# A change to a kernel

A Trainium2 kernel in raw Bass. Each change is traced through the code before it is run; then its result is given, and at the end why.

## The inputs

From the reference program:

~~~python
D_MODEL = 1024
BATCH = 1
SEQ = 512
DEPTH = 2
CHUNK = 64
N_META = 16
N_A_LAYERS = DEPTH // 2
N_B_LAYERS = DEPTH - N_A_LAYERS
D_RNN = 3 * D_MODEL // 2
N_LRU_BLOCKS = 16
LRU_BLOCK = D_RNN // N_LRU_BLOCKS
LRU_C = 8.0
CONV_A_WIDTH = 4
N_FOX_HEADS = 16
FOX_HEAD_DIM = D_MODEL // N_FOX_HEADS
Q_BLOCK = 128
D_FF = ((8 * D_MODEL // 3 + 255) // 256) * 256
CONV_F_WIDTH = 3
DN_ALPHA = (2 * DEPTH) ** 0.25
DN_BETA = (8 * DEPTH) ** -0.25
LN_EPS = 1e-5
SSD_D_INNER = D_MODEL
SSD_HEADDIM = 64
SSD_HEADS = SSD_D_INNER // SSD_HEADDIM
SSD_GROUPS = 2
SSD_STATE = 128
SSD_CONV = 5
SSD_CHUNK = 128
MLSTM_D = D_MODEL
MLSTM_HEADS = 8
MLSTM_HEADDIM = MLSTM_D // MLSTM_HEADS
MLSTM_CHUNK = 128
GLA_HEADS = 4
GLA_DK = D_MODEL // 2
GLA_DV = D_MODEL
GLA_HEAD_DK = GLA_DK // GLA_HEADS
GLA_HEAD_DV = GLA_DV // GLA_HEADS
GLA_RANK = 16
GLA_TAU = 16.0
GLA_CHUNK = 64
FFN_DIM = 11 * D_MODEL // 4
FFN_CONV = 3
NORM_EPS = 1e-6
SSD_XBC = SSD_D_INNER + 2 * SSD_GROUPS * SSD_STATE
def setup_inputs(seed=0):
    out = dict(first_inputs(seed))
    for name, value in second_inputs(seed + 1).items():
        if name != "x":
            out[name + "_2"] = value
    return out
def setup_inputs(seed=0):
    import zlib
    import numpy as np
    out = dict(_drawn_inputs(seed))
    spreads = {}
    factors = {'a_b_r': 25.186, 'a_b_i': 8.0, 'ab_ig_bias_2': 8.0}
    for name, (base, spread) in spreads.items():
        noise = np.random.default_rng([zlib.crc32(name.encode()), seed]).standard_normal(out[name].shape)
        drawn = base * np.exp(spread * noise) if base else spread * noise
        out[name] = jnp.asarray(drawn.astype(out[name].dtype))
    for name, factor in factors.items():
        out[name] = (out[name] * factor).astype(out[name].dtype)
    return out
~~~

## The kernel

This version passes the check below. Parts that the changes do not touch are left out, as marked.

~~~python
from contextlib import ExitStack
import concourse.bass as bass
from concourse import mybir
import numpy as np
F32 = mybir.dt.float32
ALU = mybir.AluOpType
ACT = mybir.ActivationFunctionType
AXX = mybir.AxisListType.X
ds = bass.ds
P = 128
D = 1024
KD = D // P
META = 16
SEQ = 512
T1 = META + SEQ
T2 = SEQ
# ... lines 17 to 20 left out
NF = DFF // P
# ... lines 22 to 30 left out
for _name, _count in [("lru", 32), ("lru_out", 16), ("ffn0", 68), ("fox_f", 1), ("fox", 32), ("fox_out", 8), ("ffn1", 68),
                      ("ssd_pre", 5), ("ssd", 16), ("mlstm", 32), ("mix_out", 16), ("ffn2", 68),
                      ("gla_pre", 1), ("gla", 24), ("gla_out", 8), ("ffn3", 68)]:
# ... lines 34 to 38 left out
for _name, _count in [("a_conv", 12 * 5), ("a_br", 12), ("a_bi", 12), ("a_lam", 12), ("fox_fb", 1),
                      ("ln1_g", 16), ("ln1_b", 16), ("ln2_g", 16), ("ln2_b", 16), ("norm_g", 64),
                      ("ffn0", 8 * NF), ("ffn1", 8 * NF), ("ffn2", 8 * NF), ("ffn3", 8 * NF),
# ... lines 42 to 47 left out
POS = {pq: n for n, pq in enumerate(PRODUCTS)}
# ... lines 49 to 53 left out
for _name, _up, _ks in [("lru_out", 0, (8, 4)), ("ffn0", 11, (8, 8, 6)), ("fox_out", 0, (8,)), ("ffn1", 11, (8, 8, 6)),
                        ("mix_out", 0, (8, 8)), ("ffn2", 11, (8, 8, 6)), ("gla_out", 0, (8,)), ("ffn3", 11, (8, 8, 6))]:
# ... lines 56 to 77 left out
def build(nc, x_t, units, cols, gate_w2, out):
    ctx = ExitStack()
    with ctx:
# ... lines 81 to 84 left out
        X = sb("residual", [P, KD, T1])
        Z = sb("stream", [P, KD, T1])
        A = sb("acts", [P, NF, T1])
# ... lines 88 to 112 left out
        def ps_tile(bank, T, rows=P):
# ... lines 114 to 118 left out
        def col(name, k=0, rows=P):
            if isinstance(k, int):
                return PAR[0:rows, COLS[name] + k:COLS[name] + k + 1]
            return PAR[0:rows, ds(k + COLS[name], 1)]
# ... lines 123 to 138 left out
        def S(name):
            if name not in sems:
                sems[name] = sem(name)
            return sems[name]
        NORMS = ["lru", "ffn0", "fox", "ffn1", "mixin", "mix", "ffn2in", "ffn2", "glain", "gla", "ffn3in", "ffn3"]
        SUMMED = ["mix", "ffn2", "gla", "ffn3"]
        FFNS = ["ffn0", "ffn1", "ffn2", "ffn3"]
        SUMS = KD // 2
        PER = {"mean": 1, "mu": 1, "ctr": KD, "sc": KD, "sq": KD, "spread_mu": 1, "sqsum": SUMS - 1, "var": 1, "std": 1, "rec": 1, "spread": 1, "x": KD,
               "pad": 1, "tap": 2 * NF, "conv": 2 * NF, "gelu": NF, "act": NF}
        def shared(what, name):
            return S(("ffn_" if what in ("pad", "tap", "conv", "gelu", "act") else "norm_") + what)
        def when(name, what, n):
            order = (FFNS if what in ("pad", "tap", "conv", "gelu", "act") else SUMMED if what == "sqsum" else
                     NORMS)
            return shared(what, name), n + PER[what] * order.index(name) + (what in ("conv", "act"))
# ... lines 155 to 160 stand in the diff
            return NORM_MU[:, 0:T // 4]
        def roots(T):
            return NORM_R[:, 0:T // 4]
        def root_banks(name):
            return 2 if name == "ffn0" else 4
        def spread_roots(name, T):
            return PS[:, root_banks(name):root_banks(name) + 4, 0:T // 4]
        def by_quarter(ap):
            return ap.rearrange("p (g t) -> p g t", g=4)
        def at_k(name, what):
            return shared(what, name), lambda k: when(name, what, k + 1)[1]
        q_tb, q_sb, q_st = scratch(5296, 8, 4, HALF), scratch(13744, 8, 4, P), scratch(17840, 8, HALF)
        q_product = S("quad_product")
        q_weight = S("quad_weight")
        q_moving = S("quad_moving")
        q_copied = S("quad_copied")
        q_added = S("quad_added")
        def combo(chunk, n, h):
            if chunk == CHUNKS["lru_out"]:
                return A[:, 12 + 2 * (n - 1):14 + 2 * (n - 1), :].rearrange("p a (b t) -> p (a b) t", b=2)[:, 0:h, :]
# ... lines 181 to 189 left out
        def product_done(i, b, p, q, before=0):
            return i * 14 + (14 * (b + 1 - before) + POS[p, q] + 1)
        def weight_ready(i, b, n, q):
            if isinstance(i, int) and b + i == BODIES["gla_out"]:
                return 8 * (b + i) + GLA_OUT_SUMS.index((n, q)) + 1
            return i * 8 + (8 * b + 4 * q + n)
        def copy_done(i, b, n, q, before=0):
            return i * 8 + (8 * (b + 1 - before) + 2 * (n - 1) + q + 1)
        def add_done(i, b, what, q, before=0):
            return i * 6 + (6 * (b + 1 - before) + 2 * ("11", "22", "12").index(what) + q + 1)
        def moving_ready(chunk, n):
            return 4 * chunk + n
        def out_of(name):
            return {"lru": "lru_out", "fox": "fox_out", "mix": "mix_out", "gla": "gla_out"}.get(name, name)
        def z_ready(name, k):
            last = CHUNK_LAST[CHUNKS[out_of(name)] + {"lru": 1, "fox": 0, "mix": 1, "gla": 0}.get(name, 3)]
            return add_done(0, last - 1 + k // 4, "12", (k // 2) % 2)
        def slot_left(u):
            plain = 0
            for name, first in UNITS.items():
# ... lines 210 to 221 left out
                if name == "gla" and first + 1 <= u < end:
# ... lines 223 to 241 left out
                plain += 0 if name in BODIES or name == "fox" else 4 if name == "mlstm" else 2 if name == "gla" else end - first
# ... lines 243 to 248 left out
        for name, count in [("lru", 48), ("lru_out", 0), ("ffn0", 0), ("fox_f", 1), ("fox", 0), ("fox_out", 0), ("ffn1", 0),
                            ("ssd_pre", 5), ("ssd", 16), ("mlstm", 4), ("mix_out", 0), ("ffn2", 0),
                            ("gla_pre", 1), ("gla", 2), ("gla_out", 0), ("ffn3", 0)]:
# ... lines 252 to 254 left out
        CH = [(P * q, P) for q in range(SEQ // P)] + [(SEQ, META)]
# ... lines 256 to 261 left out
        fx_ptb = A[:, 8:13, :].rearrange("p n t -> p (n t)")[:, 0:20 * P].rearrange("p (m a b) -> p m a b", m=4, a=5)
# ... lines 263 to 272 left out
        def fx_done(Q, p):
            return 7 * Q + FX_ORDER.index(p) + 1
        def fx_summed(Q, what):
            return 3 * Q + ("11", "22", "12").index(what) + 1
# ... lines 277 to 280 left out
        def apart(pe):
            pe.sem_inc(S("pe_steps"), 1)
# ... lines 283 to 290 left out
        def fox_pe(pe, unit, buffer_free, gemm, gemm_tokens, h, quads):
            def product(i, q, p):
# ... lines 293 to 329 left out
                for k in range(4):
                    if Q == 0 and p in (1, 2):
                        pe.wait_ge(*when("ffn0", "x", (k if p == 1 else 4 + k) + 1))
# ... lines 333 to 335 left out
            def turn_values(i):
                pe.wait_ge(fx_kept, fx_state(2 * i + 1, 4))
                pe.wait_ge(fx_added, fx_summed(2 * i + 1, "12"))
                for kb, (ks, kn) in enumerate(CH):
# ... lines 340 to 347 left out
            def scores(m):
# ... lines 349 to 361 left out
                else:
                    rows = lambda hh: slice(32 * hh, 32 * hh + META)
# ... lines 364 to 367 left out
                    for hh in range(2):
                        mm = nc.tensor.matmul(PSF[rows(hh), base + SEQ:base + T1], MASK_ID[0:META, 0:META], MASK_ADD[0:META, 0:META],
# ... lines 370 to 408 left out
            for m in range(FX_STEPS):
# ... lines 410 to 416 left out
                elif m % NS in (0, 3):
# ... lines 418 to 420 left out
                    quads(0, BODIES["fox_out"], UNITS["fox_out"], KD // 2, T1, CHUNKS["fox_out"], lambda k, t, e: A[:, k, t:e],
# ... lines 422 to 424 left out
        def fox_act(act, c, full):
            def keep(i, q, p):
                Q, scale = 2 * i + q, 1.0 if q else 0.125
                n = (1, 6, 7, 4).index(p) + 1
# ... lines 429 to 443 left out
            def values(i):
                act.wait_ge(fx_turned, i + 1)
                nc.scalar.activation(fx_v[i % 2][0:META, 4, :], PS[0:META, 7, 0:P], ACT.Copy)
# ... lines 447 to 459 left out
            nc.scalar.activation(sv(fx_x[0:16, :], T1), ps_tile(2 * (TILES["fox_f"] % 4), T1, 16), ACT.Identity,
                                 bias=col("fox_fb", 0, 16)).then_inc(tile_free, 1)
# ... lines 462 to 487 left out
        def fox_dve(dve, c):
            v = nc.vector
            c(v.memset(NORM_MU[:, :], 1.0))
            for q in range(2):
                for hh, r0 in enumerate(FX_GATES):
# ... lines 493 to 499 left out
            dve.wait_ge(*when("ffn0", "x", KD))
            first, second = lambda a, z: X[:, 0:4, a:z], lambda a, z: X[:, 4:8, a:z]
# ... lines 502 to 554 left out
            def turned(m):
# ... lines 556 to 561 left out
                v.tensor_copy(fx_ptb[0:META, at:at + 2, 4, 0:META], PS[0:META, m % 2, 64:P].rearrange("p (h c) -> p h c", h=2)[:, :, 0:META])
                whole = PS[:, m % 2, :].rearrange("p (a b) -> p a b", b=P)[:, :, 0:64].rearrange("p a (h c) -> p h a c", h=2)
                v.tensor_copy(fx_ptb[:, at:at + 2, 0:4, 0:META], whole[:, :, :, 0:META]).then_inc(S("fx_pt"), 1)
            def output(i, ch):
# ... lines 566 to 569 left out
                v.tensor_tensor(A[:, i, qs:qs + qn], PS[:, 2 + (5 * i + ch) % 2, 0:qn], fx_sg[i % 2][:, qs:qs + qn], ALU.mult).then_inc(S("fx_out"), 1)
# ... lines 571 to 630 left out
        SD_PICK = A[:, :, :].rearrange("p n t -> p (n t)")[0:48, 16 * T1:16 * T1 + 2048].rearrange("p (h c) -> p h c", h=16)
        row_g, row_m = (A[0:48, q, 0:T2] for q in (20, 21))
# ... lines 633 to 654 left out
        def ssd_pe(pe, unit, buffer_free, gemm, gemm_tokens, h):
# ... lines 656 to 658 left out
            for k in range(KD):
                pe.wait_ge(*when("mixin", "x", k + 1))
# ... lines 661 to 676 left out
            def turn_x(k):
# ... lines 678 to 682 left out
                for j in range(NC4):
                    mm = nc.tensor.transpose(PS[:, 7 - k % 2, P * j:P * j + P], A[:, k, P * j:P * j + P], ID[:, :])
# ... lines 685 to 827 left out
        def ssd_act(act, c, full):
# ... lines 829 to 839 left out
            def silu(q):
# ... lines 841 to 844 left out
                else:
                    a.activation(A[:, q - 4, 0:T2], sd_y[:, q % 2, :], ACT.Silu).then_inc(S("sd_xs"), 1)
            def silu_z(k):
                full("ssd", 0, 0, 8 + k)
                a.activation(A[:, 8 + k, 0:T2], PS[:, (TILES["ssd"] + 8 + k) % 2, :], ACT.Silu).then_inc(tile_free, 1)
# ... lines 850 to 885 left out
            def square(k):
                act.wait_ge(S("sd_out"), k + 1)
                a.activation(sd_sq[k], A[:, k, 0:T2], ACT.Square).then_inc(S("sd_sq"), 1)
# ... lines 889 to 920 left out
        def ssd_dve(dve, c, log1p_of_exp):
# ... lines 922 to 1018 left out
            def output(p):
                dve.wait_ge(S("sd_y"), 2 * p + 2)
                y = A[:, p, 0:T2]
                c(v.scalar_tensor_tensor(out=y, in0=y, scalar=col("d_skip", p), in1=PS[:, 6 + p % 2, :], op0=ALU.mult, op1=ALU.add))
                dve.wait_ge(tile_free, BUFS + TILES["ssd"] + 8 + p + 1)
                v.tensor_tensor(y, y, A[:, 8 + p, 0:T2], ALU.mult).then_inc(S("sd_out"), 1)
# ... lines 1025 to 1033 left out
        def ssd_norm(dve, c):
            v = nc.vector
            for g in range(2):
                dve.wait_ge(S("sd_std"), g + 1)
                c(v.reciprocal(sd_rms[:, g, :], sd_rms[:, g, :]))
                for k in range(4 * g, 4 * g + 4):
                    v.scalar_tensor_tensor(out=A[:, k, 0:T2], in0=A[:, k, 0:T2], scalar=col("ssd_norm", k), in1=sd_rms[:, g, :],
                                           op0=ALU.mult, op1=ALU.mult).then_inc(S("sd_norm"), 1)
        def ssd_pool(pool, c):
            g_ = nc.gpsimd
            pool.wait_ge(q_added, z_ready("ffn1", KD - 1))
# ... lines 1045 to 1068 left out
        def ml_qk_done(i, p):
            return i * 7 + (ML_ORDER.index(p) + 1)
        def ml_vo_done(i, p):
            return i * 7 + (VO_PRODUCT + VO_ORDER.index(p) + 1)
        def ml_qk_sum(i, what):
            return i * 3 + (("11", "22", "12").index(what) + 1)
        def ml_vo_sum(i, what):
            return i * 3 + (VO_ADDED + ("11", "22", "12").index(what) + 1)
# ... lines 1077 to 1083 left out
        def mlstm_out(act, i):
            act.wait_ge(S("ml_ot"), i)
            nc.scalar.activation(A[:, i + 7, 0:T2], PS[:, 6, :], ACT.Copy, scale=col("mlstm_norm", i - 1)).then_inc(S("ml_out"), 1)
# ... lines 1087 to 1224 left out
        def mlstm_act(act, c, full):
# ... lines 1226 to 1228 left out
            def keep_qk(i, p, first):
# ... lines 1230 to 1235 left out
                a.activation(kept(0, ML_ORDER.index(p) + 1 if p == 1 else ML_ORDER.index(p), ML_H), ml_bank(2, p), ACT.Copy,
                             scale=ML_SCALE if p == 7 else 1.0).then_inc(ml_qk_kept, 1)
            def keep_vo(i, p):
# ... lines 1239 to 1243 left out
                a.activation(kept(1, ML_ORDER.index(p) + 1 if p == 1 else ML_ORDER.index(p), ML_H), ml_bank(0, p), ACT.Copy).then_inc(ml_vo_kept, 1)
# ... lines 1245 to 1295 left out
        def mlstm_dve(dve, c, projection_blocks):
            v = nc.vector
            v.memset(ml_v[:, :, P:P + 1], 1.0).then_inc(S("ml_ones"), 1)
            def moving_blocks():
                lower, upper = lambda a, z: Z[:, 0:4, a:z], lambda a, z: Z[:, 4:8, a:z]
# ... lines 1301 to 1424 left out
        GC = 64
        NG = T2 // GC
        GLA_HEADS = 4
# ... lines 1428 to 1430 left out
        gl_kt, gl_dec, gl_st = scratch(9216, 2, NC4, P), scratch(10240, 2, NG), scratch(10256, 2, NG, 256)
# ... lines 1432 to 1435 left out
        GSTEPS = [[(0, q, q + 1) for q in range(NG - 1)], [(1, q, q - 1) for q in range(NG - 1, 0, -1)]]
# ... lines 1437 to 1445 left out
        gq_tb = A[:, 8:16, :].rearrange("p n t -> p (n t)")[:, 0:16 * GQ_H].rearrange("p (n k t) -> p n k t", n=4, k=4)
        gq_sb = A[:, 16:20, :].rearrange("p n t -> p (n t)")[:, 0:2048].rearrange("p (n k c) -> p n k c", n=4, k=4)
        gr_sb = MIXB[:, :].rearrange("p (n k c) -> p n k c", n=4, k=4)
        gq_st = A[:, 20:22, :].rearrange("p n t -> p (n t)")[:, 0:3 * GQ_H].rearrange("p (n t) -> p n t", n=3)
        def gr_st(n):
            return (NORM_MU[:, 0:GQ_H], NORM_MU[:, GQ_H:2 * GQ_H], NORM_R[:, 0:GQ_H])[n]
        def gq_done(g, p):
            return 7 * (GQ_FIRST + g) + GQ_ORDER.index(p) + 1
# ... lines 1454 to 1457 left out
        def gq_sum(g, what):
            return 3 * (GQ_FIRST + g) + ("11", "22", "12").index(what) + 1
        def gr_done(n, p):
            return 7 * (GR_FIRST + n) + GQ_ORDER.index(p) + 1
# ... lines 1462 to 1465 left out
        def gr_sum(n, what):
            return 3 * (GR_FIRST + n) + ("11", "22", "12").index(what) + 1
# ... lines 1468 to 1471 left out
        def gla_turn_bank(n, a):
            return (2 if n < GLA_HEADS - 1 else 6) + a
        def gla_turn(pe, n):
            pe.wait_ge(S("gl_y"), n + 1)
            pe.wait_ge(S("gl_lx"), min(2 * n + 4, 2 * GLA_HEADS))
            for a in range(2):
                for j in range(NC4):
                    mm = nc.tensor.transpose(PS[:, gla_turn_bank(n, a), P * j:P * j + P], gl_y[:, j, P * a:P * a + P], ID[:, :])
                mm.then_inc(S("gl_yt"), 1)
        def gla_pe(pe, unit, buffer_free, gemm, gemm_tokens, h):
            pe.wait_ge(tile_free, BUFS + TILES["gla_pre"])
            s = unit(UNITS["gla_pre"], 0, 0, 0)
            gemm(TILES["gla_pre"] % 2, [(s, 0, KD)], h, T2, 0, 48, ready=lambda k: when("glain", "x", k + 1)).then_inc(tile_full, 1)
            def tile(t):
                buffer_free("gla", 0, 0, t, 2)
                s = unit(UNITS["gla"], 0, 0, t)
                gemm((TILES["gla"] + t) % 2, [(s, 0, KD)], h, T2).then_inc(tile_full, 1)
            def operands(p, sums, u):
                if p == 1:
                    s = unit(UNITS["gla"], 0, 0, u)
                    return lambda k: W[:, s, k, :], lambda k: h(k)[:, 0:GQ_H]
                if p == 2:
                    s = unit(UNITS["gla"], 0, 0, u)
                    return lambda k: W[:, s, 4 + k, :], lambda k: h(4 + k)[:, 0:GQ_H]
                if p == 4:
                    s = unit(UNITS["gla"], 0, 0, u + 1)
# ... lines 1498 to 1508 left out
            def quad_waits(g, p):
                if p == 1:
                    if g == 0:
                        pe.wait_ge(tile_free, BUFS + TILES["gla"] + 2)
# ... lines 1513 to 1557 left out
            for n in range(GLA_HEADS):
# ... lines 1559 to 1576 left out
                for d in range(2):
                    for ch in range(NG):
# ... lines 1579 to 1581 left out
                if n + 1 < GLA_HEADS:
# ... lines 1583 to 1585 left out
                pe.wait_ge(S("gl_out"), 2 * n + 1)
                pe.wait_ge(gq_kept, gq_kept_at(2 * n, 4))
                pe.wait_ge(gq_added, gq_sum(2 * n, "12"))
                between = {3: (6,), 7: (7,), 10: (4, 5), 13: (3,)} if n + 1 < GLA_HEADS else {}
                for q, (d, ch, to) in enumerate(GSTEPS):
# ... lines 1591 to 1598 left out
                for ch in range(NG):
                    nc.tensor.matmul(PS[gl_rows(ch), 4 + ch // 2, 0:256], gl_att[gl_rows(ch), 0, ch // 2, :], gl_v[gl_rows(ch), ch // 2, :],
                                     start=True, stop=True)
                for ch in range(NG):
                    into = [d for d in range(2) if (ch > 0 if d == 0 else ch < NG - 1)]
# ... lines 1604 to 1606 left out
                    if ch % 2 == 1:
                        mm.then_inc(S("gl_o"), 1)
            pe.wait_ge(S("gl_out"), 4 + 1)
        def gla_act(act, c, full):
# ... lines 1611 to 1614 left out
            bank = lambda j: (TILES["gla"] + j) % 2
            GL_SCALE = float(P) ** -0.5
            def keep(g, p):
                n, m = g // 2, (1, 6, 7, 4).index(p)
# ... lines 1619 to 1627 left out
            def keep_gate(n, p):
                m = (1, 6, 7, 4).index(p)
# ... lines 1630 to 1636 left out
            def finish(n):
                for a in range(2):
                    act.wait_ge(S("gl_yt"), 2 * n + a + 1)
                    a_.activation(A[:, 2 * n + a, 0:T2], PS[:, gla_turn_bank(n, a), :], ACT.Copy, scale=col("gla_norm", 2 * n + a)).then_inc(S("gl_out"), 1)
            full("gla", 0, 0, 0)
            a_.activation(gl_q, PS[:, bank(0), :], ACT.Copy, scale=GL_SCALE).then_inc(tile_free, 1)
            full("gla", 0, 0, 1)
            a_.activation(gl_k, PS[:, bank(1), :], ACT.Copy).then_inc(tile_free, 1)
            for n in range(GLA_HEADS):
                act.wait_ge(S("gl_lg"), n + 1)
                for d in range(2):
                    a_.activation(gl_x[:, d, :], PS[:, 2 + d, :], ACT.Identity, bias=col("gate_b", n + 4 * d)).then_inc(S("gl_lx"), 1)
# ... lines 1649 to 1674 left out
                if n + 1 < GLA_HEADS:
                    for p in (1, 6, 7, 4):
                        keep(2 * n + 1, p)
                for j in range(NC4):
                    act.wait_ge(S("gl_o"), NC4 * n + j + 1)
# ... lines 1680 to 1682 left out
            finish(GLA_HEADS - 1)
        def gla_dve(dve, c):
# ... lines 1685 to 1696 left out
            dve.wait_ge(*when("glain", "x", KD))
            lower, upper = lambda a, z: Z[:, 0:4, a:z], lambda a, z: Z[:, 4:8, a:z]
# ... lines 1699 to 1722 left out
            for n in range(GLA_HEADS):
# ... lines 1724 to 1727 left out
                if n + 1 < GLA_HEADS:
# ... lines 1729 to 1736 left out
                for d in range(2):
# ... lines 1738 to 1742 left out
                    v.tensor_tensor(chunks(gl_ke[:, d, :]), chunks(gl_ki[:, d, :]), gl_dec[:, d, :].rearrange("p (a b) -> p a b", b=1).to_broadcast([P, NG, GC]),
# ... lines 1744 to 1752 left out
                if n + 1 < GLA_HEADS:
                    add(2 * n + 1, 2)
                for q, (d, ch, to) in enumerate(GSTEPS):
# ... lines 1756 to 1764 left out
                    if n + 1 < GLA_HEADS and q in (10, 13):
# ... lines 1766 to 1772 left out
        def gla_pool(pool):
            g_ = nc.gpsimd
            def weights(sums, u, counter, at, free):
                u += UNITS["gla"]
# ... lines 1777 to 1795 left out
            for n in range(GLA_HEADS):
                weights(gq_sb, 6 * n + 2, gq_weight, gq_weighed(2 * n, 0), quad_free(2 * n - 1))
                weights(gr_sb, 6 * n + 4, gr_weight, gr_weighed(n, 0), gate_free(n - 1))
                if n + 1 < GLA_HEADS:
                    weights(gq_sb, 6 * n + 6, gq_weight, gq_weighed(2 * n + 1, 0), quad_free(2 * n))
        @block.sync
        def _(sp):
            sp.dma_start(W[:, 0, :, :], units[0]).then_inc(w_full[0], 16)
            for q in range(4):
                sp.dma_start(X[:, 2 * q:2 * q + 2, :], x_t[:, 2 * q:2 * q + 2, :]).then_inc(x_loaded[q], 16)
# ... lines 1806 to 1813 left out
            for k in range(0, KD, 2):
                sp.wait_ge(*when("ffn3", "x", k + 2))
                sp.dma_start(out[:, k:k + 2, :], X[:, k:k + 2, META:T1]).then_inc(out_done, 16)
            sp.wait_ge(out_done, 16 * KD // 2)
        @block.tensor
        def _(pe):
# ... lines 1820 to 1829 left out
            def gemm(bank, slots, rhs, T, m0=0, m1=P, last=True, ready=None):
                for slot, first, count in slots:
                    s = slot if isinstance(slot, int) else slot()
                    for b, t, n in parts(T):
                        for q in range(count):
                            k = first + q
                            if ready and b == 0:
                                pe.wait_ge(*ready(k))
# ... lines 1838 to 1850 left out
            def x1(k):
                return X[:, k, :]
            def h2(k):
                return Z[:, k, 0:T2]
            def bank4(n):
                return 2 * (n % 4)
            def quads(i, b, u0, h, T, chunk, src, ready=None, products=PRODUCTS):
                H = T // 2
                for p, q in products:
# ... lines 1860 to 1892 left out
                    for k in range(h):
                        if ready and q == 0 and p in (1, 2):
                            pe.wait_ge(*ready(k + (h if p == 2 else 0)))
# ... lines 1896 to 1898 left out
            def down(name, u0, b, chunk, T):
                for c, count in enumerate(KS[name]):
                    if name == "lru_out" and c == 1:
                        pe.wait_ge(S("lru_act"), 12 + 1)
                    moving = lambda k, t, e, c=c: A[:, KD * c + k, t:e]
# ... lines 1904 to 1913 left out
                    if name == "gla_out":
                        quads(0, b, u0, count // 2, T, chunk, moving, products=PRODUCTS[:2])
                        gla_turn(pe, GLA_HEADS - 1)
                        pe.wait_ge(S("gl_out"), 8 + 1)
# ... lines 1918 to 1925 left out
            def norm(name, T, centred, summed=False):
                n = T // 4
                def spread(quarters):
                    for g in range(4):
                        mm = nc.tensor.matmul(spread_roots(name, T)[:, g, :], ONES[32 * g:32 * g + 1, :], quarters[32 * g:32 * g + 1, :],
                                              start=True, stop=True)
                    return mm
                if centred:
                    pe.wait_ge(tile_free, BUFS + {"lru": TILES["ffn0"], "ffn0": TILES["fox_f"], "fox": TILES["ffn1"], "ffn1": TILES["ssd_pre"]}[name])
                    for k in range(KD):
                        pe.wait_ge(q_added, z_ready(name, k))
                        for g in range(4):
                            mm = nc.tensor.matmul(mean_squares(T)[32 * g:32 * g + 32], MEANW[:, 0, 0:32], Z[:, k, n * g:n * g + n],
                                                  start=(k == 0), stop=(k == KD - 1), skip_group_check=True)
                    mm.then_inc(shared("mean", name), 1)
                    pe.wait_ge(*when(name, "mu", 1))
                    spread(means(T)).then_inc(shared("spread_mu", name), 1)
                def squares_of(k, tile):
                    for g in range(4):
                        mm = nc.tensor.matmul(mean_squares(T)[32 * g:32 * g + 32], MEANW[:, 0, 0:32], tile[:, n * g:n * g + n],
                                              start=(k == 0), stop=(k == KD - 1), skip_group_check=True)
                    return mm
                if summed:
# ... lines 1949 to 1955 stand in the diff
                pe.wait_ge(*when(name, "rec", 1))
                spread(roots(T)).then_inc(shared("spread", name), 1)
            def ffn(n, T, h, before):
                name = f"ffn{n}"
                normed = lambda k: when(before, "x", k + 1)
                pe.wait_ge(tile_free, BUFS + TILES[name])
                with pe.Fori(0, NF // 2) as i:
                    quads(i, BODIES[name], UNITS[name], KD // 2, T, CHUNKS[name], lambda k, t, e: h(k)[:, t:e], ready=normed)
                down(name, UNITS[name] + 2 * NF, BODIES[name] + NF // 2, CHUNKS[name] + 1, T)
            credit(pe, "ml_bcast")
            pe.sem_inc(q_product, 14)
            pe.wait_ge(consts_ready, 1)
            rc = scratch(1600, 3, T1)
            with pe.Fori(0, 4) as i:
                def lru_tile(j, slot, fn):
                    buffer_free("lru", i, 12, j, 4)
                    fn(bank4(j)).then_inc(tile_full, 1)
                def dense_tile(j, u):
                    s = unit(0, i, 8, u)
                    here = (lambda k: (x_loaded[k // 2], 16)) if j == 0 else None
                    lru_tile(j, s, lambda bank: gemm(bank, [(s, 0, KD)], x1, T1, ready=here))
# ... lines 1977 to 1980 left out
                for g in range(2):
                    s = unit(0, i, 8, 4 + g)
                    at = 4 + 3 * g
                    def piece(o, k, b, t, n, first=False):
                        (r0, r1), (c0, c1) = LRU_CROSSED.get((o, k), ((0, P), (0, P)))
                        return nc.tensor.matmul(PS[c0:c1, bank4(at + o) + b, 0:n], W[r0:r1, s, LRU_PIECES.index((o, k)), c0:c1],
# ... lines 1987 to 2012 left out
            norm("ffn1", T1, True)
            norm("mixin", T2, False)
# ... lines 2015 to 2017 left out
            norm("mix", T2, False, summed=True)
            norm("ffn2in", T2, False)
            ffn(2, T2, h2, "ffn2in")
            norm("ffn2", T2, False, summed=True)
            norm("glain", T2, False)
            gla_pe(pe, unit, buffer_free, gemm, gemm_tokens, h2)
            projection("gla_out", T2)
            norm("gla", T2, False, summed=True)
            norm("ffn3in", T2, False)
            ffn(3, T2, h2, "ffn3in")
            norm("ffn3", T2, False, summed=True)
        @block.scalar
        def _(act):
            c = Chain(act, s_act)
            credit(act, "ml_out")
            act.sem_inc(tile_free, BUFS)
            act.sem_inc(q_copied, 8)
# ... lines 2035 to 2062 left out
                        body(0, b)
                        body(1, b)
                        continue
                    with act.Fori(0, 2) as i:
                        body(i, b + 2 * c)
            def project(name, T):
                down(name, BODIES[name], T)
                squares(name, T)
            def squares(name, T):
                if T == T2:
                    norm_of = {"mix_out": "mix", "gla_out": "gla"}.get(name, name)
                    for k in range(KD):
                        act.wait_ge(q_added, z_ready(norm_of, k))
                        nc.scalar.activation(scratch(SQ_AT, KD, T2)[:, k, :], Z[:, k, 0:T2], ACT.Square).then_inc(shared("sq", norm_of), 1)
            def norm(name, T, src, centred, ready, ready_n, eps):
                if centred:
                    act.wait_ge(*when(name, "mean", 1))
# ... lines 2080 to 2088 stand in the diff
                    for k in range(KD):
                        act.wait_ge(*when(name, "sc", k + 1))
                        nc.scalar.activation(X[:, k, :], Z[:, k, :], ACT.Identity, bias=bias_col(name, k)).then_inc(shared("x", name), 1)
            def bias_col(name, k):
                return {"lru": col("ln1_b", k), "ffn0": col("ln2_b", k), "fox": col("ln1_b", 8 + k), "ffn1": col("ln2_b", 8 + k)}[name]
            def ffn(n, T):
                name = f"ffn{n}"
                off, H, b = 2 if T == T1 else 1, T // 2, BODIES[f"ffn{n}"]
                xp, y, g = scratch(0, 4, 532), scratch(2128, 4, T1), scratch(4240, 2, T1)
                par = COLS[name]
                nc.scalar.activation(SMALL[:, 110 + n:111 + n], SMALL[:, 182:183], ACT.Gelu_apprx_tanh)
                def tap(i, j):
                    w0 = 16 * i + (par + 8 * (j // 2) + 4 * (j % 2))
                    w = lambda k: PAR[:, w0 + k:w0 + k + 1] if isinstance(w0, int) else PAR[:, ds(w0 + k, 1)]
                    nc.scalar.activation(y[:, j, 0:T], xp[:, j, 0:T], ACT.Identity, bias=w(3), scale=w(0)).then_inc(shared("tap", name), 1)
                def convolved(i):
                    copies(i, b, T, (2, 3))
                    act.wait_ge(*when(name, "act", i * 2))
                    for q in range(2):
                        act.wait_ge(q_product, product_done(i, b, 4, q))
                        act.wait_ge(*when(name, "conv", i * 4))
# ... lines 2110 to 2116 left out
                def gelu(i):
                    for q in range(2):
                        act.wait_ge(*when(name, "conv", i * 4 + (q + 1)))
                        nc.scalar.activation(g[:, q, 0:T], y[:, 2 * q, 0:T], ACT.Gelu_apprx_tanh).then_inc(shared("gelu", name), 1)
                copies(0, b, T, (1,))
                act.wait_ge(*when(name, "pad", 1))
# ... lines 2123 to 2137 left out
            with act.Fori(0, 4) as i:
# ... lines 2139 to 2152 left out
                for g, dst, b in ((0, r, "a_br"), (1, ig, "a_bi")):
                    for j in range(3):
                        full("lru", i, 12, 4 + 3 * g + j)
                        nc.scalar.activation(sv(dst[:, j, :], T1), ps_tile(2 * ((4 + 3 * g + j) % 4), T1), ACT.Sigmoid,
                                             bias=col(b, i * 3 + j)).then_inc(tile_free, 1)
# ... lines 2158 to 2168 left out
            z_src = lambda k: Z[:, k, :]
# ... lines 2170 to 2176 left out
            norm("ffn1", T1, z_src, True, *at_k("ffn1", "ctr"), 180)
            x2 = lambda k: X[:, k, META:T1]
            norm("mixin", T2, x2, False, *at_k("ffn1", "x"), 181)
# ... lines 2180 to 2182 left out
            norm("mix", T2, None, False, None, None, 181)
            norm("ffn2in", T2, x2, False, *at_k("mix", "x"), 181)
            ffn(2, T2)
            norm("ffn2", T2, None, False, None, None, 181)
            norm("glain", T2, x2, False, *at_k("ffn2", "x"), 181)
            gla_act(act, c, full)
            project("gla_out", T2)
            norm("gla", T2, None, False, None, None, 181)
            norm("ffn3in", T2, x2, False, *at_k("gla", "x"), 181)
            ffn(3, T2)
            norm("ffn3", T2, None, False, None, None, 181)
        @block.vector
        def _(dve):
            c = Chain(dve, s_dve)
            v = nc.vector
            dve.sem_inc(q_added, 6)
            credit(dve, "lru_act", "fx_out", "gl_out", "ffn_conv", "ffn_act")
# ... lines 2200 to 2225 left out
            def acts_of(c):
                return lambda k0, k1, a, z: A[:, KD * c + k0:KD * c + k1, a:z]
            def down(name, T):
                H, chunk = T // 2, CHUNKS[name] + (name in FFNS)
                b = BODIES[name] + (NF // 2 if name in FFNS else 0)
                for part in range(len(KS[name])):
# ... lines 2232 to 2235 left out
                    def body(i):
                        if part > 0:
                            dve.wait_ge(q_added, add_done(i, b + 2 * (part - 1), "12", 1))
                        for what, p, n in (("11", 2, 1), ("21", 4, 4), ("22", 5, 3), ("12", 3, 2)):
                            for q in range(2):
                                m, t = 2 * q + (what[0] == "2"), H * (what[1] == "2")
                                z, x, add = Z[:, i * 4 + m, t:t + H], X[:, i * 4 + m, t:t + H], kept(q, n, H)
# ... lines 2243 to 2271 left out
            def projected(name, T, ready):
                for c in range(len(KS[name])):
                    dve.wait_ge(*ready[c])
# ... lines 2275 to 2277 left out
            def ln(name, g, k0):
                dve.wait_ge(*when(name, "spread_mu", 1))
                for k in range(KD):
                    dve.wait_ge(q_added, z_ready(name, k))
                    v.tensor_tensor(by_quarter(Z[:, k, :]), by_quarter(Z[:, k, :]), spread_roots(name, T1), ALU.subtract).then_inc(shared("ctr", name), 1)
                reciprocal_roots(name, T1)
                for k in range(KD):
                    dve.wait_ge(*when(name, "ctr", k + 1))
                    v.scalar_tensor_tensor(out=by_quarter(Z[:, k, :]), in0=by_quarter(Z[:, k, :]), scalar=col(g, k0 + k),
                                           in1=spread_roots(name, T1), op0=ALU.mult, op1=ALU.mult).then_inc(shared("sc", name), 1)
            def reciprocal_roots(name, T):
                dve.wait_ge(*when(name, "std", 1))
                v.reciprocal(roots(T), roots(T)).then_inc(shared("rec", name), 1)
                dve.wait_ge(*when(name, "spread", 1))
            def rms_in(name, g, into=None):
                reciprocal_roots(name, T2)
                for k in range(KD):
                    v.scalar_tensor_tensor(out=by_quarter(Z[:, k, 0:T2]), in0=by_quarter(X[:, k, META:T1]), scalar=col("norm_g", g * 8 + k),
                                           in1=spread_roots(name, T2), op0=ALU.mult, op1=ALU.mult).then_inc(shared("x", name), 1)
                    if into is not None and k == KD // 2 - 1:
                        dve.wait_ge(*when(name, "x", KD // 2))
                        moving(CHUNKS[into], 1, KD // 2, lambda k0, k1, a, z: Z[:, k0:k1, a:z], T2 // 2, T2)
                if into is not None:
                    dve.wait_ge(*when(name, "x", KD))
                    for m in range(2, 5):
# ... lines 2303 to 2312 stand in the diff
                off, H, b, chunk = 2 if T == T1 else 1, T // 2, BODIES[f"ffn{n}"], CHUNKS[f"ffn{n}"]
                xp, y, g = scratch(0, 4, 532), scratch(2128, 4, T1), scratch(4240, 2, T1)
                par = COLS[name]
                c(v.memset(xp[:, :, 0:2], 0.0))
                v.memset(xp[:, :, T + off:T + 2] if T == T2 else xp[:, :, 0:2], 0.0).then_inc(shared("pad", name), 1)
                if T == T1:
                    for m in range(1, 5):
                        dve.wait_ge(*when(before, "x", KD // 2 if m == 1 else KD))
                        moving(chunk, m, KD // 2, lambda k0, k1, a, z: X[:, k0:k1, a:z], H, T)
                def body(i):
                    for what, p, keep in (("11", 2, 1), ("22", 5, 3), ("12", 3, 2)):
                        for q in range(2):
                            dve.wait_ge(q_product, product_done(i, b, p, q))
                            dve.wait_ge(q_copied, copy_done(i, b, keep, q))
                            row, at = {"11": (2 * q + 1, off), "22": (2 * q, off + H), "12": (2 * q + 1, off + H)}[what]
                            v.tensor_tensor(xp[:, row, at:at + H], kept(q, keep, H), quad_bank(q, p, H), ALU.add).then_inc(q_added, 1)
                    def conv(j, order):
                        dve.wait_ge(*when(name, "tap", i * 4 + order))
# ... lines 2331 to 2333 left out
                        v.scalar_tensor_tensor(out=y[:, j, 0:T], in0=xp[:, j, 2:2 + T], scalar=PAR[:, ds(w0 + 2, 1)],
                                               in1=y[:, j, 0:T], op0=ALU.mult, op1=ALU.add).then_inc(shared("conv", name), 1)
# ... lines 2336 to 2339 left out
                    for q in range(2):
                        dve.wait_ge(*when(name, "gelu", i * 2 + (q + 1)))
                        dve.wait_ge(*when(name, "conv", i * 4 + (q + 3)))
                        v.tensor_tensor(A[:, i * 2 + q, 0:T], g[:, q, 0:T], y[:, 2 * q + 1, 0:T], ALU.mult).then_inc(shared("act", name), 1)
# ... lines 2344 to 2347 left out
                dve.wait_ge(*when(name, "act", KD))
# ... lines 2349 to 2351 left out
                dve.wait_ge(*when(name, "act", NF))
# ... lines 2353 to 2378 left out
            def lru_scan(i):
# ... lines 2380 to 2389 left out
                for j in range(3):
                    dve.wait_ge(tile_free, i * 12 + (BUFS + 10 + j))
                    v.tensor_tensor(A[:, i * 3 + j, :], gg[:, j, :], r[:, j, :], ALU.mult).then_inc(S("lru_act"), 1)
# ... lines 2393 to 2396 left out
            c.end(3)
            lru_conv(3)
            dve.wait_ge(S("lru_act"), 9 + 1)
            for n in range(1, 5):
                moving(CHUNKS["lru_out"], n, 4, acts_of(0), T1 // 2, T1)
            lru_scan(3)
            dve.wait_ge(S("lru_act"), 12 + 1)
            for n in range(1, 5):
                moving(CHUNKS["lru_out"] + 1, n, 2, acts_of(1), T1 // 2, T1)
            down("lru_out", T1)
            ln("lru", "ln1_g", 0)
            ffn(0, T1, "lru")
            ln("ffn0", "ln2_g", 0)
            fox_dve(dve, c)
            dve.wait_ge(*when("ffn0", "x", KD))
            projected("fox_out", T1, [(S("fx_out"), 5 * KD + 1)])
# ... lines 2413 to 2418 stand in the diff
            mlstm_dve(dve, c, lambda: [moving(CHUNKS["mix_out"], n, KD // 2, acts_of(0), T2 // 2, T2) for n in range(1, 5)])
            down("mix_out", T2)
            rms_out("mix", 1)
            rms_in("ffn2in", 2, "ffn2")
            ffn(2, T2, "ffn2in")
            rms_out("ffn2", 3)
            rms_in("glain", 4)
            gla_dve(dve, c)
            projected("gla_out", T2, [(S("gl_out"), 8 + 1)])
            rms_out("gla", 5)
            rms_in("ffn3in", 6, "ffn3")
            ffn(3, T2, "ffn3in")
            rms_out("ffn3", 7)
        @block.gpsimd
        def _(pool):
            c = Chain(pool, s_pool)
            g = nc.gpsimd
            c(g.memset(ONES[:, :], 1.0))
            for q, n in enumerate((D, 512, 256)):
# ... lines 2438 to 2446 left out
            def weights(i, b, u0, h):
# ... lines 2448 to 2452 left out
                    row = lambda r, half: W[:, slots[2 * q + r], half * h:half * h + h, :]
                    s = lambda n: weight(q, n)[:, 0:h, :]
                    if n == 1:
                        pool.wait_ge(q_product, product_done(i, b, 5, q, before=1))
                        g.tensor_tensor(s(1), row(1, 0), row(1, 1), ALU.add).then_inc(q_weight, 1)
                    if n == 2:
                        pool.wait_ge(q_product, product_done(i, b, 6, q, before=1))
                        pool.wait_ge(q_weight, weight_ready(i, b, 1, q))
                        g.tensor_tensor(s(2), s(1), row(0, 0), ALU.subtract).then_inc(q_weight, 1)
                    if n == 3:
                        pool.wait_ge(q_product, product_done(i, b, 7, q, before=1))
                        g.tensor_tensor(s(3), row(0, 0), row(1, 0), ALU.subtract).then_inc(q_weight, 1)
                    if n == 4:
                        pool.wait_ge(q_product, product_done(i, b, 3, q, before=1))
                        pool.wait_ge(q_weight, weight_ready(i, b, 2, q))
                        g.tensor_tensor(s(4), row(0, 1), s(2), ALU.subtract).then_inc(q_weight, 1)
# ... lines 2469 to 2475 stand in the diff
                    loaded_rows(q)
                    for n in range(1, 5):
                        combination(n, q)
            def down(name):
                b, u0 = BODIES[name], UNITS[name]
                if name in FFNS:
                    pool.wait_ge(*when(*{"ffn0": ("lru", "ctr", KD), "ffn1": ("fox", "ctr", KD), "ffn2": ("mix", "x", KD), "ffn3": ("gla", "x", KD)}[name]))
                    with pool.Fori(0, NF // 2) as i:
                        weights(i, b, u0, KD // 2)
                    b, u0 = b + NF // 2, u0 + 2 * NF
                for part, count in enumerate(KS[name]):
                    if name == "gla_out":
                        weights(0, b, u0, count // 2)
                        weights(1, b, u0, count // 2)
                        continue
                    with pool.Fori(0, 2) as i:
                        weights(i, b + 2 * part, u0 + KD * part, count // 2)
            def sums(name, what, src):
                for k in range(1, SUMS):
                    pool.wait_ge(*when(name, what, k + 1))
                    if k > 1:
# ... lines 2497 to 2502 stand in the diff
            fox_pool(pool)
            down("fox_out")
            down("ffn1")
            ssd_pool(pool, c)
# ... lines 2507 to 2520 stand in the diff
def _layout(inputs):
    f = {k: np.asarray(v) for k, v in inputs.items()}
    units = np.zeros((N_UNITS, P, KD, P), np.float32)
    at = [0]
    def put(w, c0, n=P, into=0):
        t = _unit_cols(w, c0, n)
        for k in range(0, t.shape[1], KD):
            q = min(KD, t.shape[1] - k)
            units[at[0], :, 0:q, into:into + n] = t[:, k:k + q]
            at[0] += 1
    def at_phase(name):
        assert at[0] == UNITS[name], (name, at[0], UNITS[name])
    def put_out(w):
        for k in range(0, w.shape[0], KD * P):
            for m in range(KD):
                put(w[k:k + KD * P], m * P)
# ... lines 2537 to 2543 left out
    for g in range(4):
# ... lines 2545 to 2547 left out
        for w in (f["a_w_r"][0], f["a_w_i"][0]):
# ... lines 2549 to 2551 left out
            for q, (o, k) in enumerate(LRU_PIECES):
# ... lines 2553 to 2569 left out
    put_ffn("ffn1", f["f_w_in"][1], f["f_w_out"][1])
# ... lines 2571 to 2591 left out
    put_ffn("ffn2", f["ffn_w_up_2"][0], f["ffn_w_down_2"][0])
# ... lines 2593 to 2596 left out
    at_phase("gla")
# ... lines 2598 to 2605 left out
    put_ffn("ffn3", f["ffn_w_up_2"][1], f["ffn_w_down_2"][1])
# ... lines 2607 to 2623 left out
    vec("norm_g", f["norm_g_2"])
    for n, (w, b) in enumerate(((f["f_conv_w"][0], f["f_conv_b"][0]), (f["f_conv_w"][1], f["f_conv_b"][1]),
# ... lines 2626 to 2654 left out
~~~

## The check

Each version is built for the chip and then run in the instruction-level simulator with its race detector on. The run must end, and the outputs must be finite and agree with the reference within bounds. A version can fail by a data race, a semaphore race, a deadlock, NaN or inf, wrong values, a read of memory that it has not written, or a refusal by the build. The simulator fills memory that was never written with NaN and refuses most reads of bytes that still belong to an earlier tile. The race detector takes semaphore waits and drains, with what follows from them, as order. Queue order serves between TensorE's matmuls and transposes, except in the row-tile case below; on another engine it does not order a compute instruction's write after an earlier compute instruction's read, whatever the distance. It also counts as data races, when nothing orders them, two engines on one PSUM bank and 32-partition quadrant, reads included; two matmuls from different row tiles of one tiling mode into one bank and quadrant; and two Pool instructions in which different Q7 cores both read or both write the same 16 partitions, the cores being counted from each operand's start partition. A wait on an engine's compute instruction covers its earlier compute instructions. Most reads of SBUF or PSUM bytes last written under another tensor's name are refused, padding included.

## Change 1, to the kernel above

~~~diff
--- before.py
+++ after.py
@@ -155,6 +155,17 @@
         def credit(eng, *names):
             for name in names:
                 eng.sem_inc(S(name), 1)
+        OWN_TILES = KD - 3
+        def pool_added(name, n):
+            return S("norm_pool"), (KD - OWN_TILES) * SUMMED.index(name) + n
+        def pool_scaled(name, n):
+            return mixin_squared((KD - OWN_TILES) * SUMMED.index(name) + n + OWN_SQUARES)
+        OWN_SQUARES = KD // 2
+        def mixin_squared(n):
+            return shared("sc", "mixin"), KD * (NORMS.index("ffn1") + 1) + n
+        MIXIN_SQUARES = (0, 4, 1, 5, 2, 6, 3, 7)
+        ADDED_TO = {"ffn2in": "mix", "glain": "ffn2", "ffn3in": "gla"}
+        ADDED_SQUARES = (5, 6, 0, 7, 1, 2, 3, 4)
         def mean_squares(T):
             return PS[:, 1, 0:T // 4]
         def means(T):
@@ -1949,7 +1960,13 @@
                     pe.wait_ge(tile_free, BUFS + {"mix": TILES["ffn2"], "ffn2": TILES["gla_pre"], "gla": TILES["ffn3"], "ffn3": TILES["end"]}[name])
                     pe.wait_ge(*when(name, "sqsum", SUMS - 1))
                     squares_of(0, NORM_MU[:, 0:T])
-                for k in range(SUMS if summed else 0, KD):
+                for n_th, k in enumerate(MIXIN_SQUARES if name == "mixin" else ()):
+                    pe.wait_ge(*(mixin_squared(k + 1) if k < OWN_SQUARES else when(name, "sq", k - OWN_SQUARES + 1)))
+                    mm = squares_of(n_th, A[:, k, 0:T])
+                for n_th, k in enumerate(ADDED_SQUARES if name in ADDED_TO else ()):
+                    pe.wait_ge(*when(name, "sq", n_th + 1))
+                    mm = squares_of(n_th, A[:, k, 0:T])
+                for k in range(SUMS if summed else 0, KD if name not in ADDED_TO and name != "mixin" else 0):
                     pe.wait_ge(*when(name, "sq", k + 1))
                     mm = squares_of(k, scratch(SQ_AT, KD, T2)[:, k, :] if summed else A[:, k, 0:T])
                 mm.then_inc(shared("var", name), 1)
@@ -2080,9 +2097,14 @@
                     nc.scalar.activation(means(T), mean_squares(T), ACT.Copy).then_inc(shared("mu", name), 1)
                 spare = 96 + NORMS.index(name)
                 nc.scalar.activation(SMALL[:, spare:spare + 1], SMALL[:, eps:eps + 1], ACT.Sqrt)
-                for k in range(KD if ready else 0):
-                    act.wait_ge(ready, ready_n(k))
+                for k in (ADDED_SQUARES if name in ADDED_TO else range(OWN_SQUARES, KD) if name == "mixin" else range(KD if ready else 0)):
+                    if name in ADDED_TO and k >= OWN_TILES:
+                        act.wait_ge(*pool_added(ADDED_TO[name], k - OWN_TILES + 1))
+                    else:
+                        act.wait_ge(ready, ready_n(k))
                     nc.scalar.activation(A[:, k, 0:T], src(k), ACT.Square).then_inc(shared("sq", name), 1)
+                if name == "mixin":
+                    act.sem_inc(shared("sq", name), OWN_SQUARES)
                 act.wait_ge(*when(name, "var", 1))
                 nc.scalar.activation(roots(T), mean_squares(T), ACT.Sqrt, bias=SMALL[:, eps:eps + 1]).then_inc(shared("std", name), 1)
                 if centred:
@@ -2303,10 +2325,16 @@
                         moving(CHUNKS[into], m, KD // 2, lambda k0, k1, a, z: Z[:, k0:k1, a:z], T2 // 2, T2)
             def rms_out(name, g):
                 reciprocal_roots(name, T2)
-                for k in range(KD):
+                for k in range(OWN_TILES, KD):
+                    v.scalar_tensor_tensor(out=by_quarter(Z[:, k, 0:T2]), in0=by_quarter(Z[:, k, 0:T2]), scalar=col("norm_g", g * 8 + k),
+                                           in1=spread_roots(name, T2), op0=ALU.mult, op1=ALU.mult).then_inc(shared("sc", name), 1)
+                for k in range(OWN_TILES):
                     c(v.scalar_tensor_tensor(out=by_quarter(Z[:, k, 0:T2]), in0=by_quarter(Z[:, k, 0:T2]), scalar=col("norm_g", g * 8 + k),
                                              in1=spread_roots(name, T2), op0=ALU.mult, op1=ALU.mult))
                     v.tensor_tensor(X[:, k, META:T1], X[:, k, META:T1], Z[:, k, 0:T2], ALU.add).then_inc(shared("x", name), 1)
+                dve.wait_ge(*when(name, "x", OWN_TILES))
+                dve.wait_ge(*pool_added(name, KD - OWN_TILES))
+                dve.sem_inc(shared("x", name), KD - OWN_TILES)
                 dve.wait_ge(*when(name, "x", KD))
             def ffn(n, T, before):
                 name = f"ffn{n}"
@@ -2413,6 +2441,9 @@
             ln("fox", "ln1_g", 8)
             ffn(1, T1, "fox")
             ln("ffn1", "ln2_g", 8)
+            for k in range(OWN_SQUARES):
+                dve.wait_ge(*when("ffn1", "x", k + 1))
+                v.tensor_tensor(A[:, k, 0:T2], X[:, k, META:T1], X[:, k, META:T1], ALU.mult).then_inc(mixin_squared(0)[0], 1)
             dve.wait_ge(*when("ffn1", "x", KD))
             rms_in("mixin", 0)
             ssd_dve(dve, c, log1p_of_exp)
@@ -2469,7 +2500,10 @@
                 if isinstance(i, int) and b + i == BODIES["gla_out"]:
                     loaded_rows(0)
                     loaded_rows(1)
+                    pool.wait_ge(S("gl_o"), GLA_HEADS * NG // 2)
                     for n, q in GLA_OUT_SUMS:
+                        if (n, q) == (1, 1):
+                            pool.wait_ge(S("gl_yt"), 2 * GLA_HEADS)
                         combination(n, q)
                     return
                 for q in range(2):
@@ -2497,6 +2531,10 @@
                         pool.wait_ge(*when(name, what + "sum", k - 1))
                     T = src(0).shape[-1]
                     g.tensor_tensor(NORM_MU[:, 0:T], src(0) if k == 1 else NORM_MU[:, 0:T], src(k), ALU.add).then_inc(shared(what + "sum", name), 1)
+            def rms_out(name):
+                for k in range(OWN_TILES, KD):
+                    pool.wait_ge(*pool_scaled(name, k - OWN_TILES + 1))
+                    g.tensor_tensor(X[:, k, META:T1], X[:, k, META:T1], Z[:, k, 0:T2], ALU.add).then_inc(S("norm_pool"), 1)
             sq = lambda k: scratch(SQ_AT, KD, T2)[:, k, :]
             down("lru_out")
             down("ffn0")
@@ -2507,14 +2545,17 @@
             mlstm_pool(pool, c)
             down("mix_out")
             sums("mix", "sq", sq)
+            rms_out("mix")
             down("ffn2")
             sums("ffn2", "sq", sq)
+            rms_out("ffn2")
             gla_pool(pool)
-            pool.wait_ge(S("gl_out"), 8 + 1)
             down("gla_out")
             sums("gla", "sq", sq)
+            rms_out("gla")
             down("ffn3")
             sums("ffn3", "sq", sq)
+            rms_out("ffn3")
 def _unit_cols(w, c0, n=P):
     k = w.shape[0] // P
     return w[:, c0:c0 + n].reshape(k, P, n).transpose(1, 0, 2)
~~~

### Trace

1. The hunks in order.
 - Helpers: `OWN_TILES` is 5 and `OWN_SQUARES` is 4. `norm_pool` is a new semaphore, `norm_sc` gains counts, and two orders of squares are added.
 - PE norm: the order and waits of the bank 1 sums for `mixin` and the three `ADDED_TO` norms.
 - ACT norm: squares into `A[:, k, 0:T2]` in a new order. `mixin` does only k = 4..7, then `act.sem_inc(shared("sq", name), OWN_SQUARES)`.
 - DVE `rms_out`: tiles 5..7 are scaled only and tiles 0..4 stay whole, then two waits and a `sem_inc` of 3 on `norm_x`.
 - DVE before `rms_in("mixin")`: squares of tiles 0..3 into A.
 - Pool `weights` for `gla_out`: waits on `gl_o` and `gl_yt` replace the `gl_out` wait.
 - Pool `rms_out`: `X += Z` for tiles 5..7, called after each `sums`.

2. `norm_sc` counts. The four centred norms (`lru`, `ffn0`, `fox`, `ffn1`) give 8 each, 32 in all. `mixin_squared(n)` is 8*(3+1)+n = 32+n, and the four DVE squares bring 33..36. `pool_scaled("mix", 1)` is 32+0+1+4 = 37, the first scaled tile. `ffn2` starts at 40, `gla` at 43, and `ffn3` ends at 48. Each `rms_out` adds exactly 3, so the numbers fit. ACT's old waits stop at 32. All increments are DVE's own.

3. `norm_pool` counts. `pool_added("mix", 1..3)` is 1..3, `ffn2` 4..6, `gla` 7..9, `ffn3` 10..12. Pool adds one per tile, three per call, in that order. These agree.

4. `norm_x` counts for `mix` (index 5, base 40). DVE gives 41..45 with tiles 0..4. It then waits for 45, waits for `norm_pool` 3, and adds 3 to reach 48. Could the bare increment overtake an add still in the DVE pipe? `dve.wait_ge(*when(name, "x", OWN_TILES))` stands in front of it and closes that. The last output DMAs wait for 6 and 8 of `ffn3`; both are met only after the Pool wait, so tiles 5..7 are final when they leave.

5. Pool `rms_out`, tile 5. Z was written by the DVE instruction that raised `norm_sc` to 37, and Pool waits for 37. Earlier readers of that X tile are the `mixin` squares on ACT and `rms_in` on DVE. The wait on DVE's later instruction covers its earlier ones, and DVE had waited for ACT's `std`. Next, `rms_in("ffn2in")` overwrites Z, but DVE has waited for `norm_pool` 3. Both inputs are SBUF, start at partition 0 and have shape [128, 512], so each Q7 core keeps its own partitions. DVE works on tiles 0..4 meanwhile, which are disjoint.

6. Could this part deadlock? Pool finishes `sums("mix")` before waiting for 37. DVE's scaling needs only `spread`, which depends on those sums. DVE then waits for Pool, which waits for nothing further. No cycle arises, and `down("ffn2")` comes after on Pool.

7. ACT and PE for `ffn2in`. ACT's first k is 5 and waits for `norm_pool` 1; then 6 waits for 2, 0 for `norm_x` 41, 7 for `norm_pool` 3, and 1..4 for 42..45. PE waits `sq` n_th+1 and reads `A[:, 5]`, `A[:, 6]`, `A[:, 0]`... in the same order. `start` falls on n_th 0 and `stop` on n_th 7. All eight increments come from completed squares. Bank 1 was last read by ACT's root for `mix`, before the first new square. Good.

8. PE for `mixin`. The order is 0,4,1,5,2,6,3,7, with start on the first and stop on the last. Tiles 0..3 wait for `norm_sc` 33..36, each raised by the DVE multiply that writes that tile. DVE waits for `norm_x` of `ffn1` before reading X. Earlier PE reads of A in the down projection of `ffn1` are behind `z_ready`, and those for the sums of its norm are behind its `norm_x`, which ACT raises only after `var`. These four tiles are ordered.

9. Tiles 4..7 on `norm_sq`. What else can meet these waits? `when("mixin","sq", k - 4 + 1)` is 8*4+1..4 = 33..36. ACT issues `nc.scalar.activation(A[:, k, 0:T2], src(k), ACT.Square)` four times, each adding one on completion. It then reaches
 `act.sem_inc(shared("sq", name), OWN_SQUARES)`
 which adds 4. Nothing waits between the last square and this line; the next line waits on `var`, after it. The Trainium skill's PSUM page says that a sequencer-only instruction waits only for earlier ones to be dispatched, not completed, so its increment is no completion signal.

10. Run with values. The semaphore stands at 32 when ACT's last x wait (k = 7) passes. The square of tile 7 is pushed and the bare increment may fire while it is still in flight. Tiles 4..6 may already have given 35, so the value jumps to 39. PE's wait for 36, meant for tile 7, is met with the square of tile 7 unfinished. If ACT runs behind and all x counts are present, the jump can be from 32 to 36 and meet all four waits at once. Is there a line that holds it? The DVE counterpart in step 4 has its wait on its own count before `sem_inc`; this place has none. PE's waits on `norm_sc` order DVE only. So waits 33..36 can be met either by the squares' increments or by the bare one, and PE's read of `A[:, 7]` loses its order too.

11. `gla_out` weights. `gl_o` gives 4 per head (odd `ch`), 16 in total, equal to `GLA_HEADS * NG // 2`. `gl_yt` gives 2 per head, 8 in total. The last turn comes after `PRODUCTS[:2]` on PE, but the removed wait on `gl_out` 9 already needed that turn, through `finish(3)`. No new cycle therefore. Which combination slots overlap `gl_y`, and where (1, 1) stands in `GLA_OUT_SUMS`, lie in omitted lines and are left undecided.

12. Weighing. Counts, the Pool adds, the order of sums and the final stores hold up. The unguarded increment of 4 on `norm_sq` is met early, at the `mixin` norm, well before the `gla_out` change. It is first a semaphore ambiguity, with the unordered read of A as its consequence. A semaphore race is the forecast. Some doubt remains, since a simulator that orders the bare increment behind the activations would let it through.

Verdict before the run: it fails with a semaphore race (chance of passing: 30 in 100).

### Result

The version failed with a semaphore race.

~~~text
SemaphoreRace: PE (I-5518) waits for semaphore $145 norm_sq >= 33, which can be met by Activation (I-11534) (incremented it to 33) and also by Activation (I-11541) (incremented it to 40): on hardware the wait may pass after either.
~~~

## Trying a fix

Steps 9 and 10 found this. Activation (I-11534) is the first `mixin` square, taking `norm_sq` to 33; I-11541 is the bare `act.sem_inc` of 4, shown ending at 40. The increment needs ACT's own wait for 36 in front, as DVE's has.

~~~diff
--- before.py
+++ after.py
@@ -2105,4 +2105,5 @@
                     nc.scalar.activation(A[:, k, 0:T], src(k), ACT.Square).then_inc(shared("sq", name), 1)
                 if name == "mixin":
+                    act.wait_ge(*when(name, "sq", KD - OWN_SQUARES))
                     act.sem_inc(shared("sq", name), OWN_SQUARES)
                 act.wait_ge(*when(name, "var", 1))
~~~

The new wait is for 8*4+4 = 36, which only the four completed squares can supply, so the bare increment follows every increment that PE's waits for 33 to 36 count. No cycle arises, since the squares need only `ffn1` x counts. The final count stays 40. The remaining risk is a fault hidden behind this one, chiefly the `gl_o` and `gl_yt` waits in the `gla_out` weights, whose slots are in omitted lines. Chance of passing: 80 in 100.

The patched version passed the check.

The run confirms that a wait for 36 before the bare increment removes the `norm_sq` race, and that nothing behind it fails the check; the patched version was not run on a chip. The patch cures the fault and keeps the whole change. It gives up no overlap, since ACT next waits for `var`, which follows all four squares. "The increment needs ACT's own wait for 36" is too strong: placed after the `var` wait it would be ordered too.

## Why change 1 failed

The rule that decides is the check's: a wait must not be open to an increment it does not count, unless that one is ordered after the wait or after the increments it does count. The Trainium skill's PSUM page supplies the mechanism named in step 9. Before the change ACT issued eight `mixin` squares, each with its own completion increment, and no bare one. A chip could be harmed too (not run): PE could read `A[:, k, 0:T2]` before its square lands.

The trace in hindsight. The forecast was right. Steps 9 and 10 decided it. One sentence is loose: step 10 has the semaphore at 32 when ACT's wait for k = 7 passes, but by then the squares of tiles 4..6 may have raised it to as much as 35, as its next sentences allow. The conclusion does not rest on it. Step 11 left the `gla_out` combination slots open because their lines are left out. The patched version keeps that change and passes, which settles the doubt for the simulator only. The doubt in step 12, whether the simulator orders the bare increment behind the activations, is settled: the count of 40 shows that the increment landed last in this run, but the race detector does not take that as order.

To carry over. When a change tops up a shared semaphore with a bare `sem_inc` to keep later counts, check, for each wait on a lower value, that the bare increment is ordered after the increments which that wait counts, whichever engine makes them, or after the wait itself.
